# Projection phase: the sum-of-squares and normalisation of the input tiles moved one tile further ahead on ScalarE and VectorE

A Trainium2 kernel in raw Bass, reviewed for correctness before it was run.

## The reference

~~~python
import math
import jax, jax.numpy as jnp
from jax import lax
import numpy as np
D_MODEL = 1024
BATCH = 1
SEQ = 2048
DEPTH = 1
PL_DIM = 256
MIX_WIDTH = D_MODEL
DIFF_WIDTH = MIX_WIDTH // 2
RWKV_WIDTH = MIX_WIDTH - DIFF_WIDTH
DIFF_HEAD_DIM = 64
DIFF_HEADS = DIFF_WIDTH // (2 * DIFF_HEAD_DIM)
RWKV_HEAD = 64
RWKV_HEADS = RWKV_WIDTH // RWKV_HEAD
D_DECAY_LORA = 64
D_AAA_LORA = 64
D_GATE_LORA = 160
IN_COLS = 3 * DIFF_WIDTH + 3 * RWKV_WIDTH
ROPE_THETA = 10000.0
Q_BLOCK = 128
NORM_EPS = 1e-6
SUBLN_EPS = 1e-5
GN_EPS = 64e-5
N_GROUPS = 4
EXPERTS_PER_GROUP = 8
N_EXPERTS = N_GROUPS * EXPERTS_PER_GROUP
TOP_K = 2
D_EXPERT = 512
MOE_BLOCK = 128
MAX_POS_OFFSET = 1024
kernel_name = "hymba_diffattn_rwkv7_hmoe_block"
def rms_norm(x, g, eps=NORM_EPS):
    xf = x.astype(jnp.float32)
    y = xf * lax.rsqrt(jnp.mean(xf * xf, axis=-1, keepdims=True) + eps)
    return (y * g.astype(jnp.float32)).astype(x.dtype)
def token_shift(z):
    return jnp.pad(z, ((0, 0), (1, 0), (0, 0)))[:, :-1]
def rope_tables(positions):
    half = DIFF_HEAD_DIM // 2
    inv_freq = ROPE_THETA ** (-jnp.arange(half, dtype=jnp.float32) / half)
    ang = positions.astype(jnp.float32)[..., None] * inv_freq
    return jnp.cos(ang), jnp.sin(ang)
def apply_rope(t, cos, sin):
    c = cos[:, :, None, None, :]
    s = sin[:, :, None, None, :]
    t1, t2 = jnp.split(t.astype(jnp.float32), 2, axis=-1)
    return jnp.concatenate([t1 * c - t2 * s, t2 * c + t1 * s], axis=-1).astype(t.dtype)
def diff_attention(q, k, v, lam, out_g, lam_init):
    B, S = q.shape[0], q.shape[1]
    scale = DIFF_HEAD_DIM ** -0.5
    outs = []
    for start in range(0, S, Q_BLOCK):
        end = start + Q_BLOCK
        qb = q[:, start:end]
        kb = k[:, :end]
        vb = v[:, :end]
        s = jnp.einsum('bqhmd,bkhmd->bhmqk', qb, kb,
                       preferred_element_type=jnp.float32) * scale
        causal = jnp.arange(start, end)[:, None] >= jnp.arange(end)[None, :]
        s = jnp.where(causal, s, -jnp.inf)
        prob = jax.nn.softmax(s, axis=-1)
        attn = prob[:, :, 0] - lam * prob[:, :, 1]
        outs.append(jnp.einsum('bhqk,bkhe->bqhe', attn.astype(v.dtype), vb))
    o = jnp.concatenate(outs, axis=1)
    o = rms_norm(o, out_g, SUBLN_EPS) * (1.0 - lam_init)
    return o.reshape(B, S, DIFF_WIDTH)
def rwkv7_scan(r, w, k, v, a, b):
    B, S, H, N = r.shape
    def step(state, inp):
        r_t, w_t, k_t, v_t, a_t, b_t = inp
        sa = jnp.einsum('bhvk,bhk->bhv', state, a_t)
        state = (state * w_t[:, :, None, :] + sa[..., None] * b_t[:, :, None, :]
                 + v_t[..., None] * k_t[:, :, None, :])
        y = jnp.einsum('bhvk,bhk->bhv', state, r_t)
        return state, y
    xs = tuple(jnp.moveaxis(t, 1, 0) for t in (r, w, k, v, a, b))
    s0 = jnp.zeros((B, H, N, N), jnp.float32)
    _, y = lax.scan(step, s0, xs)
    return jnp.moveaxis(y, 0, 1)
def rwkv7_time_mix(h, zr, zk, zv, mu_rkv, mu_wag, w0, w1, w2, a0, a1, a2,
                   g1, g2, k_k, k_a, r_k, gn_w, gn_b):
    B, S, _ = h.shape
    H, N = RWKV_HEADS, RWKV_HEAD
    f32 = jnp.float32
    r = zr + (token_shift(zr) - zr) * mu_rkv[0]
    k = zk + (token_shift(zk) - zk) * mu_rkv[1]
    v = zv + (token_shift(zv) - zv) * mu_rkv[2]
    dh = token_shift(h) - h
    xw = h + dh * mu_wag[0]
    xa = h + dh * mu_wag[1]
    xg = h + dh * mu_wag[2]
    w_log = -jax.nn.softplus(-(w0 + jnp.tanh(xw @ w1) @ w2).astype(f32)) - 0.5
    decay = jnp.exp(-jnp.exp(w_log))
    a = jax.nn.sigmoid((a0 + (xa @ a1) @ a2).astype(f32))
    g = (jax.nn.sigmoid(xg @ g1) @ g2).astype(f32)
    def heads(t):
        return t.reshape(B, S, H, N).astype(f32)
    r, k, v, decay, a = heads(r), heads(k), heads(v), heads(decay), heads(a)
    kk = k * k_k.reshape(H, N).astype(f32)
    kk = kk * lax.rsqrt(jnp.maximum(jnp.sum(kk * kk, axis=-1, keepdims=True), 1e-24))
    k = k * (1.0 + (a - 1.0) * k_a.reshape(H, N).astype(f32))
    y = rwkv7_scan(r, decay, k, v, -kk, kk * a)
    mu = jnp.mean(y, axis=-1, keepdims=True)
    var = jnp.mean(jnp.square(y - mu), axis=-1, keepdims=True)
    y = ((y - mu) * lax.rsqrt(var + GN_EPS)).reshape(B, S, H * N)
    y = y * gn_w.astype(f32) + gn_b.astype(f32)
    bonus = jnp.sum(r * k * r_k.astype(f32), axis=-1, keepdims=True) * v
    y = y + bonus.reshape(B, S, H * N)
    return (y * g).astype(h.dtype)
def hier_moe(h, w_group, w_expert_router, w_gate, w_up, w_down):
    B, S, D = h.shape
    T = B * S
    xt = h.reshape(T, D)
    g_logits = (xt @ w_group).astype(jnp.float32)
    g_prob = jax.nn.softmax(g_logits, axis=-1)
    g_sel = jnp.argmax(g_logits, axis=-1)
    g_w = jnp.take_along_axis(g_prob, g_sel[:, None], axis=1)[:, 0]
    e_logits_all = jnp.einsum('td,gde->tge', xt, w_expert_router).astype(jnp.float32)
    e_logits = jnp.take_along_axis(e_logits_all, g_sel[:, None, None], axis=1)[:, 0]
    top_v, top_i = lax.top_k(e_logits, TOP_K)
    e_w = jax.nn.softmax(top_v, axis=-1) * g_w[:, None]
    expert_id = g_sel[:, None].astype(jnp.int32) * EXPERTS_PER_GROUP + top_i.astype(jnp.int32)
    A = T * TOP_K
    flat_e = expert_id.reshape(A)
    flat_tok = jnp.repeat(jnp.arange(T, dtype=jnp.int32), TOP_K)
    flat_w = e_w.reshape(A)
    order = jnp.argsort(flat_e)
    se = flat_e[order]
    counts = jnp.bincount(flat_e, length=N_EXPERTS)
    starts = jnp.cumsum(counts) - counts
    pcounts = (counts + MOE_BLOCK - 1) // MOE_BLOCK * MOE_BLOCK
    pends = jnp.cumsum(pcounts)
    pstarts = pends - pcounts
    dest = pstarts[se] + (jnp.arange(A) - starts[se])
    n_blocks = -(-A // MOE_BLOCK) + N_EXPERTS
    P = n_blocks * MOE_BLOCK
    buf_tok = jnp.full((P,), T, jnp.int32).at[dest].set(flat_tok[order])
    buf_w = jnp.zeros((P,), jnp.float32).at[dest].set(flat_w[order])
    block_e = jnp.minimum(
        jnp.searchsorted(pends, jnp.arange(n_blocks) * MOE_BLOCK, side='right'),
        N_EXPERTS - 1).astype(jnp.int32)
    x_pad = jnp.concatenate([xt, jnp.zeros((1, D), xt.dtype)], axis=0)
    xb = x_pad[buf_tok].reshape(n_blocks, MOE_BLOCK, D)
    def expert_block(args):
        xblk, e = args
        return (jax.nn.silu(xblk @ w_gate[e]) * (xblk @ w_up[e])) @ w_down[e]
    yb = lax.map(expert_block, (xb, block_e)).reshape(P, D)
    yb = yb.astype(jnp.float32) * buf_w[:, None]
    y = jax.ops.segment_sum(yb, buf_tok, num_segments=T + 1)[:T]
    return y.astype(h.dtype).reshape(B, S, D)
def setup_inputs(seed: int = 0) -> dict:
    key = jax.random.key(seed)
    ks = iter(jax.random.split(key, 48))
    L, D = DEPTH, D_MODEL
    def nrm(shape, scale):
        return jax.random.normal(next(ks), shape, jnp.float32) * scale
    def gain(shape):
        return 1.0 + nrm(shape, 0.02)
    def unif(shape):
        return jax.random.uniform(next(ks), shape, jnp.float32)
    x = nrm((BATCH, SEQ, D), 1.0)
    p = nrm((DEPTH, BATCH, SEQ, PL_DIM), 1.0)
    positions = (jnp.arange(SEQ, dtype=jnp.int32)[None, :]
                 + jax.random.randint(next(ks), (BATCH, 1), 0, MAX_POS_OFFSET, dtype=jnp.int32))
    return {
        "x": x,
        "p": p,
        "positions": positions,
        "attn_norm_g": gain((L, D)),
        "w_in": nrm((L, D, IN_COLS), D ** -0.5),
        "q_norm_g": gain((L, DIFF_HEAD_DIM)),
        "k_norm_g": gain((L, DIFF_HEAD_DIM)),
        "lambda_q1": nrm((L, DIFF_HEAD_DIM), 0.1),
        "lambda_k1": nrm((L, DIFF_HEAD_DIM), 0.1),
        "lambda_q2": nrm((L, DIFF_HEAD_DIM), 0.1),
        "lambda_k2": nrm((L, DIFF_HEAD_DIM), 0.1),
        "diff_out_g": gain((L, 2 * DIFF_HEAD_DIM)),
        "mu_rkv": unif((L, 3, RWKV_WIDTH)),
        "mu_wag": unif((L, 3, D)),
        "w0": jnp.linspace(-6.0, -1.0, RWKV_WIDTH, dtype=jnp.float32)[None, :] + nrm((L, RWKV_WIDTH), 0.1),
        "w_lora_a": nrm((L, D, D_DECAY_LORA), D ** -0.5),
        "w_lora_b": nrm((L, D_DECAY_LORA, RWKV_WIDTH), 0.1 * D_DECAY_LORA ** -0.5),
        "a0": nrm((L, RWKV_WIDTH), 0.1),
        "a_lora_a": nrm((L, D, D_AAA_LORA), D ** -0.5),
        "a_lora_b": nrm((L, D_AAA_LORA, RWKV_WIDTH), 0.5 * D_AAA_LORA ** -0.5),
        "g_lora_a": nrm((L, D, D_GATE_LORA), D ** -0.5),
        "g_lora_b": nrm((L, D_GATE_LORA, RWKV_WIDTH), D_GATE_LORA ** -0.5),
        "k_k": 0.85 + nrm((L, RWKV_WIDTH), 0.02),
        "k_a": 1.0 + nrm((L, RWKV_WIDTH), 0.02),
        "r_k": nrm((L, RWKV_HEADS, RWKV_HEAD), 0.1),
        "gn_w": gain((L, RWKV_WIDTH)),
        "gn_b": nrm((L, RWKV_WIDTH), 0.02),
        "w_out": nrm((L, MIX_WIDTH, D), MIX_WIDTH ** -0.5),
        "moe_norm_g": gain((L, D)),
        "w_group": nrm((L, D, N_GROUPS), D ** -0.5),
        "w_expert_router": nrm((L, N_GROUPS, D, EXPERTS_PER_GROUP), D ** -0.5),
        "w_gate": nrm((L, N_EXPERTS, D, D_EXPERT), D ** -0.5),
        "w_up": nrm((L, N_EXPERTS, D, D_EXPERT), D ** -0.5),
        "w_down": nrm((L, N_EXPERTS, D_EXPERT, D), D_EXPERT ** -0.5),
        "w_pl": nrm((L, PL_DIM, D), PL_DIM ** -0.5),
        "pl_norm_g": gain((L, D)),
        "pl_gate_norm_g": gain((L, D)),
        "w_pl_gate": nrm((L, D, D), D ** -0.5),
    }
def reference(x, p, positions, attn_norm_g, w_in, q_norm_g, k_norm_g, lambda_q1, lambda_k1,
              lambda_q2, lambda_k2, diff_out_g, mu_rkv, mu_wag, w0, w_lora_a, w_lora_b, a0,
              a_lora_a, a_lora_b, g_lora_a, g_lora_b, k_k, k_a, r_k, gn_w, gn_b, w_out,
              moe_norm_g, w_group, w_expert_router, w_gate, w_up, w_down, w_pl, pl_norm_g,
              pl_gate_norm_g, w_pl_gate):
    B, S, _ = x.shape
    cos, sin = rope_tables(positions)
    split_at = [DIFF_WIDTH, 2 * DIFF_WIDTH, 3 * DIFF_WIDTH,
                3 * DIFF_WIDTH + RWKV_WIDTH, 3 * DIFF_WIDTH + 2 * RWKV_WIDTH]
    for i in range(DEPTH):
        lam_init = 0.8 - 0.6 * math.exp(-0.3 * i)
        hn = rms_norm(x, attn_norm_g[i])
        z = hn @ w_in[i]
        dq, dk, dv, zr, zk, zv = jnp.split(z, split_at, axis=-1)
        q = apply_rope(rms_norm(dq.reshape(B, S, DIFF_HEADS, 2, DIFF_HEAD_DIM), q_norm_g[i]), cos, sin)
        k = apply_rope(rms_norm(dk.reshape(B, S, DIFF_HEADS, 2, DIFF_HEAD_DIM), k_norm_g[i]), cos, sin)
        v = dv.reshape(B, S, DIFF_HEADS, 2 * DIFF_HEAD_DIM)
        lam = (jnp.exp(jnp.sum(lambda_q1[i].astype(jnp.float32) * lambda_k1[i].astype(jnp.float32)))
               - jnp.exp(jnp.sum(lambda_q2[i].astype(jnp.float32) * lambda_k2[i].astype(jnp.float32)))
               + lam_init)
        o_diff = diff_attention(q, k, v, lam, diff_out_g[i], lam_init)
        o_rwkv = rwkv7_time_mix(hn, zr, zk, zv, mu_rkv[i], mu_wag[i], w0[i], w_lora_a[i],
                                w_lora_b[i], a0[i], a_lora_a[i], a_lora_b[i], g_lora_a[i],
                                g_lora_b[i], k_k[i], k_a[i], r_k[i], gn_w[i], gn_b[i])
        x = x + jnp.concatenate([o_diff, o_rwkv], axis=-1) @ w_out[i]
        x = x + hier_moe(rms_norm(x, moe_norm_g[i]), w_group[i], w_expert_router[i],
                         w_gate[i], w_up[i], w_down[i])
        gate = jax.nn.sigmoid(rms_norm(x, pl_gate_norm_g[i]) @ w_pl_gate[i])
        x = x + rms_norm(p[i] @ w_pl[i], pl_norm_g[i]) * gate
    return x
_drawn_inputs = setup_inputs
def setup_inputs(seed=0):
    import zlib
    import numpy as np
    out = dict(_drawn_inputs(seed))
    spreads = {}
    factors = {'q_norm_g': 2.943,
     'k_norm_g': 2.819,
     'lambda_q2': 4.537,
     'lambda_k2': 8.0,
     'diff_out_g': 9.477,
     'w_lora_a': 7.415,
     'w_lora_b': 7.273,
     'k_k': 23.039,
     'k_a': 4.166,
     'gn_w': 14.055,
     'gn_b': 16.136,
     'pl_norm_g': 24.354,
     'pl_gate_norm_g': 22.543,
     'lambda_q1': 8.0,
     'lambda_k1': 8.0,
     'moe_norm_g': 4.365}
    for name, (base, spread) in spreads.items():
        noise = np.random.default_rng([zlib.crc32(name.encode()), seed]).standard_normal(out[name].shape)
        drawn = base * np.exp(spread * noise) if base else spread * noise
        out[name] = __import__('jax').numpy.asarray(drawn.astype(out[name].dtype))
    for name, factor in factors.items():
        out[name] = (out[name] * factor).astype(out[name].dtype)
    return out
~~~

## The kernel before

This version passed the check below.

Parts that the change does not touch are left out, as marked.

~~~python
import math
from contextlib import ExitStack, nullcontext
import numpy as np
import concourse.bass as bass
from concourse import mybir
F32 = mybir.dt.float32
I32 = mybir.dt.int32
BF16 = mybir.dt.bfloat16
U32 = mybir.dt.uint32
ALU = mybir.AluOpType
ACT = mybir.ActivationFunctionType
AX = mybir.AxisListType
P = 128
SEQ, D = 2048, 1024
TILES = SEQ // P
KD = D // P
QKV = 1536
RW = 512
NORM_EPS = 1e-6
R_W, R_A, R_G = 64, 64, 160
R_ALL = R_W + R_A + R_G
DH = 64
ROPE_THETA = 10000.0
ROUND = 1.5 * 2.0 ** 23
TWO_PI = (6.28125, 1.9350051879882812e-03, 3.019916050561733e-07)
BANK = 512
F32R = mybir.dt.float32r
PARTS = ((0, 0), (0, 1), (1, 0))
W_PASSES = ((3,), (0, 1), (2,), (4, 5))
W_ORDER = (3, 0, 1, 2, 4, 5)
W_SLOT = (1, 2, 0, 0, 1, 2)
W_PIECES = 4
Z_STAGES = 4
def phase_project(nc, t, ident):
    KP = KD // W_PIECES
# ... lines 36 to 47 left out
    Z = {key: n for n, key in enumerate(order)}
    NAMES = (("zr",), ("q", "k"), ("v",), ("zk", "zv"))
    BANKS = 4
    def by_scalar(key):
        return key[0] in ("g", "q") or (key[0] == "v" and key[1] % 2 == 0)
    ACT_EV = {key: n + 1 for n, key in enumerate(k for k in order if by_scalar(k))}
    DVE_EV = {key: n + 1 for n, key in enumerate(k for k in order if not by_scalar(k))}
    MIXED = ("zr", "zk", "zv")
    STAGED = {key: n for n, key in enumerate((name + part, i) for name, i in order if name not in ("q", "k")
# ... lines 57 to 59 left out
    with ExitStack() as ctx:
        sb = lambda n, s, d=F32: ctx.enter_context(nc.sbuf_tensor(n, s, d))
        sems = []
        def sem(name):
            sems.append(t["semctx"].enter_context(nc.semaphore(name)))
            return sems[-1]
        ps = lambda n, s: ctx.enter_context(nc.psum_tensor(n, s, F32))
# ... lines 67 to 248 left out
                for name in ("zk", "zk_past", "zv", "zv_past"):
                    store((name, i))
            for s in range(Z_STAGES):
                sp.wait_ge(out_dma[s], 16 * sum(n % Z_STAGES == s for n in STAGED.values()))
            sp.wait_ge(qT_out, 16 * TILES)
            sp.wait_ge(kT_out, 16 * TILES)
        @block.gpsimd
        def _(pool):
            for n, v in enumerate((1.0 / D, 1.0 / DH, NORM_EPS, -0.5)):
                pool.memset(pw[:, n, :], v)
            pool.memset(hT[1][:, :, P:P + 1], 0.0).then_inc(s_zero, 1)
            for n in range(DH // 2):
                pool.memset(freq[:, n:n + 1], float(ROPE_THETA ** (np.float32(-n) / np.float32(DH // 2))))
            pool.memset(half_pi[:], math.pi / 2).then_inc(s_const, 1)
            pool.drain()
            def rsqrt(out, sums, mean):
                n = out.shape[1]
                pool.tensor_tensor(ms[:, 0:n], sums, pw[:, mean, 0:n], ALU.mult)
                pool.drain()
                pool.tensor_tensor(ms[:, 0:n], ms[:, 0:n], pw[:, 2, 0:n], ALU.add)
                pool.drain()
                return pool.tensor_tensor(out, ms[:, 0:n], pw[:, 3, 0:n], ALU.pow)
            for i in range(TILES):
                pool.wait_ge(ss_done, i + 1)
                rsqrt(rstd[:, i % 2:i % 2 + 1], ss[:, i % 2:i % 2 + 1], 0).then_inc(rstd_done, 1)
                pool.drain()
            for i in range(TILES):
                pool.wait_ge(qss_done, i + 1)
                rsqrt(qrs[:], qss[:], 1).then_inc(qrs_done, 1)
                pool.drain()
        @block.scalar
        def _(act):
            def split(n):
                c, k = piece(n)
                act.wait_ge(w_raw[n % W_PIECES], 16 * (n // W_PIECES + 1))
                if n >= 3 * W_PIECES:
                    act.wait_ge(z_done, Z[("zr", TILES - 1) if c == 2 else ("k", TILES - 1)] + 1)
                nc.scalar.copy(w_part(c, 0)[:, k, :].bitcast(F32R), landing(n)).then_inc(w_high, 1)
            def square(i):
                act.wait_ge(x_in[i % 2], 16 * (i // 2 + 1))
                nc.scalar.activation(junk[:], x_sb[i % 2][:], ACT.Square, accum_out=ss[:, i % 2:i % 2 + 1]).then_inc(ss_done, 1)
            def raw(i):
                s = i % 2
                act.wait_ge(hT_psum, i + 1)
                nc.scalar.copy(hT[s][:, 0:4, 1:P + 1], pT[:, 0, :].rearrange("p (k n) -> p k n", k=4))
                nc.scalar.copy(hT[s][:, 0:4, 0:1], hT[1 - s][:, 0:4, P:P + 1]).then_inc(hTa, 1)
            def high(i):
                act.wait_ge(hTa, i + 1)
                act.wait_ge(hTd, i + 1)
                if i >= 3:
                    act.wait_ge(z_done, read_until(i - 3))
                    act.wait_ge(stash[i % 3], 16 * (i // 3))
                nc.scalar.copy(hs[i % 3][:, 0, :, :].bitcast(F32R), hT[i % 2][:]).then_inc(h_high, 1)
            def lora_mid(i):
                act.wait_ge(l1_done, i + 1)
                act.wait_ge(l1T_psum, i)
                act.wait_ge(ss_done, min(i + 2, TILES))
                several = lambda a, n, c: (l1[:, a:a + n * c].rearrange("p (n c) -> p n c", n=n), [P, n, c])
                for (out, shape), a, op in ((several(0, 2, R_W), 0, ACT.Tanh), (several(P, 2, R_A), R_W, ACT.Copy), (several(3 * P, 3, G1), 2 * P, ACT.Sigmoid)):
                    nc.scalar.activation(out, pL[:, a:a + shape[2]].unsqueeze(1).broadcast_to(shape), op)
                nc.scalar.activation(l1[:, 2 * P:3 * P], pL[:, P:2 * P], ACT.Sigmoid).then_inc(l1_act, 1)
            def evac(key):
                act.wait_ge(z_done, Z[key] + 1)
                wait_free_stage(act, key)
                n = STAGED[key]
                nc.scalar.copy(stage[n % Z_STAGES][:], pZ[:, Z[key] % BANKS, :]).then_inc(ev_act, 1)
                act.wait_ge(ev_act, ACT_EV[key])
                act.sem_inc(staged[n % Z_STAGES], 1)
            def lora_out(i):
                for name in ("w", "a"):
                    n = STAGED[(name, i)]
                    act.wait_ge(ev_dve, DVE_EV[(name, i)])
                    nc.scalar.activation(stage[n % Z_STAGES][:], stage[n % Z_STAGES][:], ACT.Sigmoid).then_inc(staged[n % Z_STAGES], 1)
                evac(("g", i))
            def l1_high_part(i):
                act.wait_ge(l1T_psum, i + 1)
                if i >= 1:
                    act.wait_ge(z_done, Z[("g", i - 1)] + 1)
                nc.scalar.copy(l1T[:, 0:3, :].bitcast(F32R), pLT[:, 0:3 * P].rearrange("p (k n) -> p k n", k=3))
                nc.scalar.copy(mid[5][0:R_W, :], pLT[0:R_W, 0:P])
                nc.scalar.copy(mid[6][R_W:P, :], pLT[R_W:P, P:2 * P])
                nc.scalar.copy(mid[3][0:3 * G1, :], pLT[0:3 * G1, 3 * P:4 * P]).then_inc(l1_high, 1)
            def split_out():
                act.wait_ge(s_lw, 8 * 16)
                nc.scalar.copy(w_rep, w_raw_out)
                nc.scalar.copy(a_rep, a_raw_out)
                nc.scalar.copy(g0_high, g0_raw)
                nc.scalar.copy(g1_pack[0:3 * G1, :], g1_raw)
                off = ident[3 * G1:P, :].unsqueeze(1).broadcast_to([P - 3 * G1, 4, P])
                nc.scalar.activation(g1_pack[3 * G1:P, :].rearrange("p (k n) -> p k n", k=4), off, ACT.Copy, scale=0.0)
                for n, rows in ((3, slice(3 * G1, P)), (5, slice(R_W, P)), (6, slice(0, R_W))):
                    last = nc.scalar.activation(mid[n][rows, :], ident[rows, :], ACT.Copy, scale=0.0)
                last.then_inc(lw_high, 1)
            act.wait_ge(s_zero, 1)
            square(0)
            raw(0)
            high(0)
            for n in range(W_PIECES):
                split(n)
            for i in range(TILES):
                if i + 1 < TILES:
                    square(i + 1)
                if i == 0:
                    act.wait_ge(s_wl_rdy, 1)
                    nc.scalar.copy(wl_parts[0], wl[:]).then_inc(wl_h, 1)
                lora_mid(i)
                if i + 1 < TILES:
                    raw(i + 1)
                    high(i + 1)
                if i >= 1:
                    lora_out(i - 1)
                l1_high_part(i)
                if i == 0:
                    split_out()
                for n in pieces_after(0, i):
                    split(n)
            lora_out(TILES - 1)
            for n in range(2 * W_PIECES, 3 * W_PIECES):
                split(n)
            act.wait_ge(s_const, 1)
            act.wait_ge(s_ang, 1)
            nc.scalar.activation(sin_t[:], ang, ACT.Sin)
            act.wait_ge(s_ang, 2)
            nc.scalar.activation(cos_t[:], turns, ACT.Sin, bias=half_pi[:], scale=-1.0).then_inc(s_trig, 1)
            def q_turned(i):
                act.wait_ge(qkT_psum, i + 1)
                act.wait_ge(qT_out, 16 * i)
                nc.scalar.copy(qkT[:, 0:4, :], pT[:, 0, :].rearrange("p (k n) -> p k n", k=4)).then_inc(qkTa, 1)
            for i in range(TILES):
                s = i % 2
                act.wait_ge(z_done, Z[("q", i)] + 1)
                if i >= 2:
                    act.wait_ge(rot_done, i - 1)
                nc.scalar.copy(qk[s][:, 0:BANK], pZ[:, Z[("q", i)] % BANKS, :]).then_inc(ev_act, 1)
                act.wait_ge(ev_act, ACT_EV[("q", i)])
                act.wait_ge(ev_dve, DVE_EV[("k", i)])
                act.wait_ge(qss_done, i)
                nc.scalar.activation(qsq[:].rearrange("p g d -> p (g d)"), qk[s], ACT.Square).then_inc(sq_done, 1)
                if i >= 1:
                    q_turned(i - 1)
                for n in pieces_after(1, i):
                    split(n)
            for i in range(TILES):
                if by_scalar(("v", i)):
                    evac(("v", i))
                if i == 0:
                    q_turned(TILES - 1)
                for n in pieces_after(2, i):
                    split(n)
        @block.vector
        def _(dve):
            def split(n):
                c, k = piece(n)
                dve.wait_ge(w_high, n + 1)
                part = lambda b: w_part(c, b)[:, k, :].bitcast(F32R)
                nc.vector.tensor_tensor(part(1), landing(n), part(0), ALU.subtract).then_inc(w_low, 1)
            def make_hn(i):
                s = i % 2
                dve.wait_ge(x_in[s], 16 * (i // 2 + 1))
                dve.wait_ge(rstd_done, i + 1)
                nc.vector.scalar_tensor_tensor(x_sb[s][:], x_sb[s][:], rstd[:, s:s + 1], gain[:], ALU.mult, ALU.mult).then_inc(hn_done, 1)
            def raw(i):
                s = i % 2
                dve.wait_ge(hT_psum, i + 1)
                nc.vector.tensor_copy(hT[s][:, 4:8, 1:P + 1], pT[:, 1, :].rearrange("p (k n) -> p k n", k=4))
                nc.vector.tensor_copy(hT[s][:, 4:8, 0:1], hT[1 - s][:, 4:8, P:P + 1]).then_inc(hTd, 1)
            def low(i):
                dve.wait_ge(h_high, i + 1)
                part = lambda k: hs[i % 3][:, k, :, :].bitcast(F32R)
                nc.vector.tensor_tensor(part(1), hT[i % 2][:], part(0), ALU.subtract).then_inc(h_low, 1)
            def evac(key):
                n = STAGED[key]
                dve.wait_ge(z_done, Z[key] + 1)
                wait_free_stage(dve, key)
                bank = pZ[:, Z[key] % BANKS, :]
                if key[0] in ("w", "a"):
                    nc.vector.tensor_tensor(stage[n % Z_STAGES][:], bank, bias[:, ("w", "a").index(key[0]), :], ALU.add).then_inc(ev_dve, 1)
                else:
                    nc.vector.tensor_copy(stage[n % Z_STAGES][:], bank).then_inc(ev_dve, 1)
                    dve.wait_ge(ev_dve, DVE_EV[key])
                    dve.sem_inc(staged[n % Z_STAGES], 1)
            def evac_mixed(name, i):
                now, past = STAGED[(name, i)], STAGED[(name + "_past", i)]
                bank = pZ[:, Z[(name, i)] % BANKS, :]
                dve.wait_ge(z_done, Z[(name, i)] + 1)
                wait_free_stage(dve, (name + "_past", i))
                nc.vector.tensor_tensor(stage[past % Z_STAGES][:], bank, mixes[name], ALU.mult)
                wait_free_stage(dve, (name, i))
                dve.drain()
                nc.vector.tensor_tensor(stage[now % Z_STAGES][:], bank, stage[past % Z_STAGES][:], ALU.subtract).then_inc(ev_dve, 1)
                dve.wait_ge(ev_dve, DVE_EV[(name, i)])
                dve.sem_inc(staged[past % Z_STAGES], 1)
                dve.sem_inc(staged[now % Z_STAGES], 1)
            def mix_lora():
                dve.wait_ge(s_mu, 3 * 16)
                dve.wait_ge(s_lora, 3 * 16)
                for k in range(KD):
                    for m, (a, b) in enumerate(((0, R_W), (R_W, R_W + R_A), (R_W + R_A, R_ALL))):
                        nc.vector.tensor_scalar(wl[:, k, 1, a:b], wl[:, k, 0, a:b], mu[:, m, k:k + 1], None, ALU.mult)
                dve.drain()
                nc.vector.tensor_tensor(wl[:, :, 0, :], wl[:, :, 0, :], wl[:, :, 1, :], ALU.subtract).then_inc(s_wl_rdy, 1)
            def angles():
                dve.wait_ge(s_pos, 16)
                dve.wait_ge(s_const, 1)
                nc.vector.tensor_copy(pos_f[:], pos_i[:])
                dve.drain()
                shape = [P, TILES, DH // 2]
                nc.vector.tensor_tensor(ang, pos_f[:].unsqueeze(2).broadcast_to(shape), freq[:].unsqueeze(1).broadcast_to(shape), ALU.mult)
                dve.drain()
                nc.vector.tensor_scalar(turns, ang, 1.0 / (2 * math.pi), ROUND, ALU.mult, ALU.add)
                dve.drain()
                nc.vector.tensor_scalar(turns, turns, ROUND, None, ALU.subtract)
                for part in TWO_PI:
                    dve.drain()
                    nc.vector.scalar_tensor_tensor(ang, turns, -part, ang, ALU.mult, ALU.add)
                dve.drain()
                nc.vector.tensor_scalar(ang, ang, math.pi, -math.pi, ALU.min, ALU.max).then_inc(s_ang, 1)
                dve.drain()
                nc.vector.scalar_tensor_tensor(turns, ang, -1.0, ang, ALU.mult, ALU.max).then_inc(s_ang, 1)
                dve.wait_ge(s_qk, 32)
                nc.vector.tensor_scalar(qk_g[:, 0, :], qk_g[:, 0, :], float(DH) ** -0.5, None, ALU.mult)
            def l1_low_part(i):
                dve.wait_ge(l1_high, i + 1)
                nc.vector.tensor_tensor(mid[0][R_W:P, :], pLT[R_W:P, 0:P], mid[0][R_W:P, :], ALU.subtract)
                nc.vector.tensor_tensor(mid[1][0:R_W, :], pLT[0:R_W, P:2 * P], mid[1][0:R_W, :], ALU.subtract)
                nc.vector.tensor_tensor(mid[4], pLT[:, 2 * P:3 * P], mid[2], ALU.subtract)
                nc.vector.tensor_tensor(mid[3][G1:2 * G1, :], pLT[G1:2 * G1, 3 * P:4 * P], mid[3][G1:2 * G1, :], ALU.subtract).then_inc(l1T_sb, 1)
            def split_out():
                dve.wait_ge(lw_high, 1)
                nc.vector.tensor_tensor(wa_low[0:R_W, :], w_raw_out[0:R_W, :], w_rep[0:R_W, :], ALU.subtract)
                nc.vector.tensor_tensor(wa_low[R_W:P, :], a_raw_out[R_W:P, :], a_rep[R_W:P, :], ALU.subtract)
                nc.vector.tensor_tensor(g0_low, g0_raw, g0_high, ALU.subtract)
                r = slice(2 * G1, 3 * G1)
                nc.vector.tensor_tensor(g1_pack[r, :], g1_raw[r, :], g1_pack[r, :], ALU.subtract).then_inc(lw_low, 1)
            dve.wait_ge(s_gain, 16)
            dve.wait_ge(s_zero, 1)
            make_hn(0)
            raw(0)
            low(0)
            for n in range(W_PIECES):
                split(n)
            mix_lora()
            for i in range(TILES):
                if i + 1 < TILES:
                    make_hn(i + 1)
                if i == 0:
                    dve.wait_ge(s_mu_r, 16)
                    evac_mixed("zr", 0)
                if i + 1 < TILES:
                    raw(i + 1)
                    low(i + 1)
                if i == 0:
                    dve.wait_ge(wl_h, 1)
                    dve.wait_ge(l1_done, 1)
                    for n in range(4):
                        k = slice(n * KD // 4, (n + 1) * KD // 4)
                        nc.vector.tensor_tensor(wl_parts[1][:, k], wl[:, k], wl_parts[0][:, k], ALU.subtract).then_inc(wl_l, 1)
                if i >= 1:
                    evac_mixed("zr", i)
                if i >= 1:
                    evac(("w", i - 1))
                    evac(("a", i - 1))
                l1_low_part(i)
                if i == 0:
                    split_out()
                    dve.wait_ge(s_out, 2 * 16)
                for n in pieces_after(0, i):
                    split(n)
            evac(("w", TILES - 1))
            evac(("a", TILES - 1))
            for n in range(2 * W_PIECES, 3 * W_PIECES):
                split(n)
            angles()
            dve.wait_ge(s_trig, 1)
            def k_turned(i):
                dve.wait_ge(qkT_psum, i + 1)
                dve.wait_ge(kT_out, 16 * i)
                nc.vector.tensor_copy(qkT[:, 4:8, :], pT[:, 1, :].rearrange("p (k n) -> p k n", k=4)).then_inc(qkTd, 1)
            def rotate(i):
                s, h = i % 2, DH // 2
                q3 = qn[s].rearrange("p (g d) -> p g d", d=DH)
                dve.wait_ge(ev_act, ACT_EV[("q", i)])
                if i >= 2:
                    dve.wait_ge(qkT_psum, i - 1)
                nc.vector.tensor_tensor(qn[s].rearrange("p (a g d) -> p a g d", a=2, d=DH), qk[s].rearrange("p (a g d) -> p a g d", a=2, d=DH),
                                        qk_g[:].unsqueeze(2).broadcast_to([P, 2, 8, DH]), ALU.mult)
                dve.drain()
                half = [P, 32, h]
                flat = lambda x: x.rearrange("p g (h d) -> p (g h) d", h=2)
                nc.vector.tensor_tensor(flat(by_cos[:]), flat(q3), cos_t[:, i:i + 1, :].broadcast_to(half), ALU.mult)
                nc.vector.tensor_tensor(flat(by_sin[:]), flat(q3), sin_t[:, i:i + 1, :].broadcast_to(half), ALU.mult)
                dve.wait_ge(sq_done, i + 1)
                nc.vector.tensor_reduce(qss[:], qsq[:], AX.X, ALU.add).then_inc(qss_done, 1)
                dve.drain()
                nc.vector.tensor_tensor(q3[:, :, 0:h], by_cos[:, :, 0:h], by_sin[:, :, h:DH], ALU.subtract)
                nc.vector.tensor_tensor(q3[:, :, h:DH], by_cos[:, :, h:DH], by_sin[:, :, 0:h], ALU.add)
                if i >= 1:
                    k_turned(i - 1)
                dve.drain()
                dve.wait_ge(qrs_done, i + 1)
                nc.vector.tensor_tensor(q3, q3, qrs[:].unsqueeze(2).broadcast_to([P, 16, DH]), ALU.mult).then_inc(rot_done, 1)
            for i in range(TILES):
                dve.wait_ge(z_done, Z[("k", i)] + 1)
                nc.vector.tensor_copy(qk[i % 2][:, BANK:D], pZ[:, Z[("k", i)] % BANKS, :]).then_inc(ev_dve, 1)
                dve.wait_ge(ev_dve, DVE_EV[("k", i)])
                rotate(i)
                for n in pieces_after(1, i):
                    split(n)
            for i in range(TILES):
                if not by_scalar(("v", i)):
                    evac(("v", i))
                if i == 0:
                    k_turned(TILES - 1)
                for n in pieces_after(2, i):
                    split(n)
            dve.wait_ge(s_mu_kv, 32)
            for i in range(TILES):
                evac_mixed("zk", i)
                evac_mixed("zv", i)
        @block.tensor
        def _(pe):
            def transposes(i):
                pe.wait_ge(hn_done, i + 1)
                pe.wait_ge(hTa, i)
                pe.wait_ge(hTd, i)
                for k in range(KD):
                    last = nc.tensor.transpose(pT[:, k // 4, (k % 4) * P:(k % 4 + 1) * P], x_sb[i % 2][:, k * P:(k + 1) * P], ident[:])
                last.then_inc(hT_psum, 1)
            def free_bank(key):
                n = Z[key] - BANKS
                if n >= 0:
                    if by_scalar(order[n]):
                        pe.wait_ge(ev_act, ACT_EV[order[n]])
                    else:
                        pe.wait_ge(ev_dve, DVE_EV[order[n]])
                return pZ[:, Z[key] % BANKS, :]
            def chunk(p, i, name, c):
                m = p * TILES + i
                bank = free_bank((name, i))
                for k in range(KD):
                    if i == 0 and k % KP == 0:
                        pe.wait_ge(w_low, W_ORDER.index(c) * W_PIECES + k // KP + 1)
                    for a, b in PARTS:
                        h = hs[m % 3][:, a, k, 1:P + 1] if p == 0 else hs_again[m % 3][:, a, k, :]
                        last = nc.tensor.matmul(bank, h.bitcast(F32R), w_part(c, b)[:, k, :].bitcast(F32R),
                                                start=(k == 0 and a == b == 0), stop=(k == KD - 1 and a == 1))
                last.then_inc(z_done, 1)
            def lora_in(i):
                pe.wait_ge(h_low, i + 1)
                pe.wait_ge(l1_act, i)
                for k in range(KD):
                    if i == 1 and k % (KD // 4) == 0:
                        pe.wait_ge(wl_l, k // (KD // 4) + 1)
                    for shifted in (0, 1):
                        for a, b in PARTS:
                            last = nc.tensor.matmul(pL[:, 0:R_ALL], hs[i % 3][:, a, k, 1 - shifted:P + 1 - shifted].bitcast(F32R), wl_parts[b][:, k, shifted, :],
                                                    start=(k == 0 and not shifted and a == b == 0), stop=(k == KD - 1 and shifted == 1 and a == 1))
                last.then_inc(l1_done, 1)
            def lora_in_first(i):
# ... lines 608 to 668 left out
def phase_constants(nc, t, ident):
    with ExitStack() as ctx:
        s_id = t["semctx"].enter_context(nc.semaphore("C_ident"))
        s_z = t["semctx"].enter_context(nc.semaphore("C_zero_row"))
        zero = ctx.enter_context(nc.sbuf_tensor("zero_row", [1, QKV], F32))
# ... lines 674 to 685 left out
HEADS = 4
SUBLN_EPS = 1e-5
LAM_INIT = 0.8 - 0.6 * math.exp(0.0)
MASKED = -1e30
WIDE = BANK + BANK // 2
def phase_attention(nc, t, ident, ahead, spent=()):
    G = HEADS * TILES
    HEAD = [g // TILES for g in range(G)]
    ROW = [g % TILES if HEAD[g] % 2 == 0 else TILES - 1 - g % TILES for g in range(G)]
    KEYS = [(i + 1) * P for i in ROW]
    CH = [-(-w // WIDE) for w in KEYS]
    EDGE = [[(c * (KEYS[g] // P) // CH[g]) * P for c in range(CH[g] + 1)] for g in range(G)]
    W = [[EDGE[g][c + 1] - EDGE[g][c] for c in range(CH[g])] for g in range(G)]
    PAIRS = [(g, c) for g in range(G) for c in range(CH[g])]
    PAIR0 = [sum(CH[:g]) for g in range(G + 1)]
    N = len(PAIRS)
    UN = [-(-w // BANK) for w in KEYS]
    U = [[min(BANK, KEYS[g] - u * BANK) for u in range(UN[g])] for g in range(G)]
    UNIT0 = [sum(UN[:g]) for g in range(G + 1)]
    MULTI = [sum(n > 1 for n in CH[:g]) for g in range(G + 1)]
# ... lines 706 to 713 left out
    with ExitStack() as ctx:
        sb = lambda n, s, d=F32: ctx.enter_context(nc.sbuf_tensor(n, s, d))
        sem = lambda n: t["semctx"].enter_context(nc.semaphore(n))
        ps = lambda n, s: ctx.enter_context(nc.psum_tensor(n, s, F32))
# ... lines 718 to 1003 left out
HV = 8
CK = 64
DECAY = math.exp(-0.5)
GN_EPS = 64e-5
LEVELS = (1, 2, 4, 8, 16, 32)
# ... lines 1009 to 1020 left out
AB = "ab"
PE_JOBS = ["cum", "G3a", "G3b", "G1a", "G1b", "G2a", "G2b",
# ... lines 1023 to 1027 left out
PREP_JOBS = ("cum", "pc", "T0", "T1", "T2", "T3")
TAIL = ("Wa", "Wb", "MN0", "MN1", "RT0", "RT1", "Y0", "S0", "S1", "Ya", "Yb", "sqy", "s1", "yc", "s2", "yn", "ysum", "rsy", "out")
PREP = PREP_JOBS + ("P", "cumsb", "Pex", "sqk", "vcopy", "kp", "ssk", "kkn", "Ah", "Bh", "bon", "T_init", "rkv", "kk0", "rsk", "ex", "b", "Kh", "Rh", "rk", "bv")
ACT_EV = ["Tr0", "X1a", "X1b", "Wa", "Wb", "Tr1", "P", "cumsb", "X2a", "X2b", "sqk", "Tr2", "X3a", "X3b", "Y0", "Pex",
          "Tr3", "X4a", "X4b", "pc", "Tr4", "sqy", "X5a", "X5b", "T0", "T1", "T2", "T3", "Tr5", "vcopy", "D"]
DVE_EV = ["G3a", "G3b", "G1a", "G1b", "G2a", "G2b", "TX1a", "TX1b", "kp", "TX2a", "TX2b", "MN0", "MN1", "ssk", "S0", "TX3a", "TX3b",
          "bon", "RT0", "RT1", "kkn", "S1", "Ya", "Yb", "Bh", "Ah", "TX4a", "TX4b", "s1", "yc", "s2", "TX5a", "TX5b", "yn"]
POOL_EV = ["kk0", "ex", "rkv", "Rh", "rk", "rsk", "T_init", "b", "Kh", "rsy", "bv", "out"]
MAIN_JOBS = [n for n in PE_JOBS if n not in PREP_JOBS]
BANKS = 6
QUARTER = P // 4
CHUNKS = (slice(0, CK), slice(CK, 2 * CK))
# ... lines 1040 to 1047 left out
def ahead_inputs(nc, ctx, top):
    sem = lambda n: ctx.enter_context(nc.semaphore(n))
# ... lines 1050 to 1055 left out
def ahead_masks(nc, mixes, masks, ahead):
    right = lambda n, shape, d=F32: masks.enter_context(nc.sbuf_tensor(n, shape, d, side="right"))
    ahead["mix"] = [mixes.enter_context(nc.sbuf_tensor(f"d_mix{s}", [P, D], F32, side="right")) for s in range(2)]
# ... lines 1059 to 1103 left out
def phase_rwkv(nc, t, ident, ahead):
    with ExitStack() as ctx:
        sb = lambda n, s, d=F32: ctx.enter_context(nc.sbuf_tensor(n, s, d))
        sem = lambda n: t["semctx"].enter_context(nc.semaphore(n))
# ... lines 1108 to 1114 left out
        AD = two("c_AD", [P, 2, HV, DH])
# ... lines 1116 to 1119 left out
        T = two("c_T", [P, HV, CK])
        TT = two("c_TT", [P, HV, CK]); TP = sb("c_TP", [P, 4, 2, CK]); X = sb("c_X", [P, 2, 4, CK])
        WU = sb("c_WU", [P, HV, 2, DH]); RpT = sb("c_RpT", [P, 4, P]); Y0 = sb("c_Y0", [P, RW])
        MT = sb("c_MT", [P, 2, 4, DH]); NN = sb("c_NN", [P, 2, 4, DH]); St = sb("c_Stmp", [P, 4, DH])
        S = [two(f"c_S{k}", [P, 4, DH]) for k in range(2)]
        y = sb("c_y", [P, RW]); s1 = sb("c_s1", [P, HV]); s2 = sb("c_s2", [P, HV]); rsy = sb("c_rsy", [P, HV]); yo = sb("c_yo", [P, RW])
        tiny = sb("c_tiny", [P, HV])
        ps = ctx.enter_context(nc.psum_tensor("p_ring", [P, 8, BANK], F32))
        z_in = ahead["z_in"]; g_in = [sem(f"C_g_in{k}") for k in range(2)]; par = sem("C_params"); o_out = sem("C_out")
        cs_p = sem("C_zero_state"); passed = t["passed"] = sem("passed")
        PE = Events(sem("C_pe"), PE_JOBS); AC = Events(sem("C_act"), ACT_EV)
        DV = Events(sem("C_dve"), DVE_EV); PO = Events(sem("C_pool"), POOL_EV)
# ... lines 1132 to 1612 left out
GROUPS, PER_GROUP = 4, 8
EXPERTS = GROUPS * PER_GROUP
DX = 512
KX = DX // P
BLOCKS = 2 * SEQ // P + EXPERTS
SLOTS = 3
DOWN_SLOTS = 2
PRELOADED = 2
RING = 4
GRAIN = 2 * DX
LOW = -3e38
PL = 256
# ... lines 1625 to 1667 left out
def phase_out(nc, t, ident, logits, emb, ahead):
    with ExitStack() as ctx:
        sb = lambda n, s, d=F32: ctx.enter_context(nc.sbuf_tensor(n, s, d))
        sem = lambda n: t["semctx"].enter_context(nc.semaphore(n))
# ... lines 1672 to 1678 left out
        ps = lambda n, s: ctx.enter_context(nc.psum_tensor(n, s, F32))
# ... lines 1680 to 1850 left out
EARLY = 10
LATE = TILES - EARLY
def pl_order(a, b, first, second):
    return [(first, a), (first, a + 1)] + [job for i in range(a, b - 2) for job in ((second, i), (first, i + 2))] + [(second, b - 2), (second, b - 1)]
PL_JOBS = pl_order(0, EARLY, "turn", "embed") + pl_order(EARLY, TILES, "turn", "embed")
PL_TURNED = [PL_JOBS.index(("turn", i)) + 1 for i in range(TILES)]
PL_DONE = [PL_JOBS.index(("embed", i)) + 1 for i in range(TILES)]
PL_COPIES = [("w", 0)] + pl_order(0, EARLY, "split", "copy") + [("w", 1)]
PL_COPIES += [half for job in pl_order(EARLY, TILES, "split", "copy") for half in ((job, job + (1,)) if job[0] == "copy" else (job,))]
PL_SPLIT = [PL_COPIES.index(("split", i)) + 1 for i in range(TILES)]
PL_COPIED = [PL_COPIES.index(("copy", i)) + 1 for i in range(TILES)]
PL_W_HIGH = PL_COPIES.index(("w", 1)) + 1
PL_W_LOW = 1 + EARLY + 1
def phase_route(nc, t, logits, wts, dest, ids, tab, ends, order, wgu, wd, gu_in, up_in, dn_in, emb, ident, rows_of):
    with ExitStack() as ctx:
        sb = lambda n, s, d=F32: ctx.enter_context(nc.sbuf_tensor(n, s, d))
        sem = lambda n: t["semctx"].enter_context(nc.semaphore(n))
        E = EXPERTS
# ... lines 1869 to 1887 left out
        ps_i = ctx.enter_context(nc.psum_tensor("pr_ids", [P, BANK], F32))
        ps_r = ctx.enter_context(nc.psum_tensor("pr_rank", [P, BANK], F32)); ps_t = ctx.enter_context(nc.psum_tensor("pr_total", [P, BANK], F32))
        pT = [[sb(f"r_pT{s}{k}", [P, PL // P, P], F32R) for k in range(2)] for s in range(2)]
        pT_raw = [scratch[:, 6, s * PL:(s + 1) * PL] for s in range(2)]; pl_st = [emb["pl"][:, s, :] for s in range(2)]
        p_pT = ctx.enter_context(nc.psum_tensor("pr_pT", [P, 2, PL], F32)); p_pl = ctx.enter_context(nc.psum_tensor("pr_pl", [P, 2, 2, BANK], F32))
# ... lines 1893 to 2157 left out
def phase_experts(nc, t, ident, ids, tab, ends, order, wgu, wd, gu_in, up_in, dn_in, w_plg, fin, emb, rows_of, y_out):
    with ExitStack() as ctx:
        sb = lambda n, s, d=F32: ctx.enter_context(nc.sbuf_tensor(n, s, d))
        sem = lambda n: t["semctx"].enter_context(nc.semaphore(n))
        ring = [sb(f"e_w_part{k}", [P, RING, GRAIN], F32R) for k in range(2)]
        idx = rows_of["idx"]; x = rows_of["x"]; xT = [sb(f"e_xT{k}", [P, KD, P], F32R) for k in range(2)]
        sg = sb("e_silu", [P, DX]); h = sb("e_h", [P, DX]); hT = [sb(f"e_hT{k}", [P, KX, P], F32R) for k in range(2)]; y = ctx.enter_context(nc.sbuf_tensor("e_y", [P, D], F32, side="right"))
        ps = lambda n, s: ctx.enter_context(nc.psum_tensor(n, s, F32))
# ... lines 2166 to 2414 left out
def final_inputs(nc, t):
    sb = lambda n, s: t["semctx"].enter_context(nc.sbuf_tensor(n, s, F32))
    sem = lambda n: t["semctx"].enter_context(nc.semaphore(n))
# ... lines 2418 to 2423 left out
def phase_final(nc, t, ident, wq, wq_at, wts, dest, fin, emb, ends, y_out):
    with ExitStack() as ctx:
        sb = lambda n, s, d=F32: ctx.enter_context(nc.sbuf_tensor(n, s, d))
        sem = lambda n: t["semctx"].enter_context(nc.semaphore(n))
        g_gain = sb("f_gate_gain", [P, D]); p_gain = sb("f_pl_gain", [P, D])
        idx = [[sb(f"f_idx{s}{k}", [P, 1], U32) for k in range(2)] for s in range(2)]
        y = [[ctx.enter_context(nc.sbuf_tensor(f"f_y{s}{k}", [P, D], F32, side="right")) for k in range(2)] for s in range(2)]
# ... lines 2431 to 2436 left out
        ps = lambda n, s: ctx.enter_context(nc.psum_tensor(n, s, F32))
# ... lines 2438 to 2518 left out
        def _(act):
            def square(i):
                act.wait_ge(ss_done, i)
                act.wait_ge(x2_done, i + 1)
# ... lines 2523 to 2563 left out
            turned(EARLY + 5)
            square(0)
            copied(EARLY + 4)
            copy_hT(0)
            copied(EARLY + 5)
            square(1)
            square_pl(0)
            for i in range(TILES):
# ... lines 2572 to 2575 left out
                if i + 2 < TILES:
                    square(i + 2)
                if i + 1 < TILES:
                    square_pl(i + 1)
# ... lines 2580 to 2695 left out
def block_kernel(nc, a):
    with ExitStack() as ctx:
        sb = lambda n, s, d=F32: ctx.enter_context(nc.sbuf_tensor(n, s, d))
        dram = lambda n, s, d=F32: nc.dram_tensor(n, s, d).ap()
# ... lines 2700 to 2708 left out
        with ExitStack() as early:
# ... lines 2710 to 2712 left out
            logits = shared.enter_context(nc.sbuf_tensor("router_logits", [P, TILES, GROUPS + EXPERTS], F32, side="right"))
            shared.enter_context(nc.sbuf_tensor("two_sets", [P, 2 * KD * BANK], F32, side="right"))
# ... lines 2715 to 2718 left out
        with first_mix:
# ... lines 2720 to 2724 left out
            gu_in = [ctx.enter_context(nc.semaphore(f"E_gate_in{s}")) for s in range(SLOTS)]
            up_in = [ctx.enter_context(nc.semaphore(f"E_up_in{s}")) for s in range(SLOTS)]
            dn_in = [ctx.enter_context(nc.semaphore(f"E_down_in{s}")) for s in range(DOWN_SLOTS)]
# ... lines 2728 to 2733 left out
            emb["in"], emb["pe"], emb["act"], emb["low"] = (ctx.enter_context(nc.semaphore(f"PL_{n}")) for n in ("in", "pe", "act", "low"))
            emb["out"] = [ctx.enter_context(nc.semaphore(f"PL_out{k}")) for k in range(2)]
            phase_out(nc, t, ident, logits, emb, ahead)
        with ExitStack() as moe:
            with shared:
                moe.enter_context(nc.sbuf_tensor("w_gate_up_slots_1_2", [P, SLOTS - 1, 2, KD, DX], F32))
                wgu = nc.alloc_sbuf_tensor_at("w_gate_up_sb", [P, SLOTS, 2, KD, DX], F32, offset=slots_at)
                wd = moe.enter_context(nc.sbuf_tensor("w_down_sb", [P, DOWN_SLOTS, KX, D], F32))
                rows_of = {"idx": moe.enter_context(nc.sbuf_tensor("e_idx", [P, 1], U32)), "x": moe.enter_context(nc.sbuf_tensor("e_x", [P, D], F32)),
                           "idx_ready": ctx.enter_context(nc.semaphore("E_idx")), "x_in": ctx.enter_context(nc.semaphore("E_x_in"))}
                phase_route(nc, t, logits, wts, dest, ids, tab, ends, order, wgu, wd, gu_in, up_in, dn_in, emb, ident, rows_of)
            y_out = ctx.enter_context(nc.semaphore("E_y_store")); fin["p"] = ctx.enter_context(nc.sbuf_tensor("f_p", [P, LATE, PL], F32, side="right"))
            phase_experts(nc, t, ident, ids, tab, ends, order, wgu, wd, gu_in, up_in, dn_in, w_plg, fin, emb, rows_of, y_out)
        phase_final(nc, t, ident, w_plg, slots_at, wts, dest, fin, emb, ends, y_out)
INPUTS = ["x", "p", "positions", "attn_norm_g", "w_in", "q_norm_g", "k_norm_g", "lambda_q1", "lambda_k1", "lambda_q2", "lambda_k2",
# ... lines 2749 to 2751 left out
def kernel(**inputs):
# ... lines 2753 to 2758 left out
    for name in INPUTS:
        arr = _np.ascontiguousarray(inputs[name])
        arrays[f"in_{name}_dram"] = arr
        aps[name] = nc.dram_tensor(f"in_{name}_dram", arr.shape, _mybir.dt.from_np(arr.dtype), kind="ExternalInput").ap()
    aps["out"] = nc.dram_tensor("out_dram", (1, SEQ, D), F32, kind="ExternalOutput").ap()
# ... lines 2764 to 2766 left out
~~~

## The change

The first pass of the projection normalises each x tile, transposes it and feeds the zr and LoRA matmuls. The change takes the statistics (`square`) and the scaling (`make_hn`) off the top of each trip and runs them one tile earlier, in the middle of the preceding trip. The normalised tile is then ready before TensorE asks for its transposes, so the wait through ScalarE, GpSimd and VectorE hides behind the zr and LoRA work. Tile 1 is handled ahead of the loop, and trip i prepares tile i + 2.

~~~diff
--- before.py
+++ after.py
@@ -344,18 +344,19 @@
             raw(0)
             high(0)
             for n in range(W_PIECES):
                 split(n)
+            square(1)
             for i in range(TILES):
-                if i + 1 < TILES:
-                    square(i + 1)
                 if i == 0:
                     act.wait_ge(s_wl_rdy, 1)
                     nc.scalar.copy(wl_parts[0], wl[:]).then_inc(wl_h, 1)
                 lora_mid(i)
                 if i + 1 < TILES:
                     raw(i + 1)
                     high(i + 1)
+                if i + 2 < TILES:
+                    square(i + 2)
                 if i >= 1:
                     lora_out(i - 1)
                 l1_high_part(i)
                 if i == 0:
@@ -487,11 +488,10 @@
             low(0)
             for n in range(W_PIECES):
                 split(n)
             mix_lora()
+            make_hn(1)
             for i in range(TILES):
-                if i + 1 < TILES:
-                    make_hn(i + 1)
                 if i == 0:
                     dve.wait_ge(s_mu_r, 16)
                     evac_mixed("zr", 0)
                 if i + 1 < TILES:
@@ -504,8 +504,10 @@
                         k = slice(n * KD // 4, (n + 1) * KD // 4)
                         nc.vector.tensor_tensor(wl_parts[1][:, k], wl[:, k], wl_parts[0][:, k], ALU.subtract).then_inc(wl_l, 1)
                 if i >= 1:
                     evac_mixed("zr", i)
+                if i + 2 < TILES:
+                    make_hn(i + 2)
                 if i >= 1:
                     evac(("w", i - 1))
                     evac(("a", i - 1))
                 l1_low_part(i)
~~~

## The check

The check is the build for the chip, then a run in the instruction-level simulator with its race detector on. The run must end, and the outputs must be finite and agree with the reference within bounds. The ways it can end:

A. it passes
B. a data race: two accesses to the same memory (SBUF, PSUM or DRAM) that nothing orders, a PSUM bank conflict among them
C. a semaphore race: a wait that different increments can meet, or an increment or clear that is not ordered with a wait and can change what the wait sees
D. deadlock or hang: instructions wait on each other for ever, whether the build finds the cycle, the simulator stops, or the run times out
E. NaN or inf turns up in an output or on the way
F. wrong values: finite, but they differ from the reference by more than the check allows
G. a read of memory that was never written or still holds another tile's data, or an access out of bounds
H. the build refuses the kernel: no space, an operand or instruction that the hardware rules do not allow, or a check of the builder such as low-precision accumulation
I. the chip stops the program with an error

## The review, before the run

**Counts.** `square(0)` and `square(1)` come before the loop. Trips 0..13 then issue `square(2)`..`square(15)`, which makes 16 increments of `ss_done`. `make_hn` follows the same pattern, so `hn_done` also reaches 16. The wait in `lora_mid`, `min(i + 2, TILES)`, is met by squares issued in earlier trips. For i = 15 it asks for 16, and `square(15)` ran in trip 13.

**`ss` and `rstd` slots.** `square(i+2)` rewrites `ss[:, i%2]`, which GpSimd read for tile i. ScalarE has passed `raw(i+1)`, which waits for `hT_psum >= i+2`. That needs `make_hn(i+1)`, hence `rstd_done >= i+2`, so the old read is over. The same chain covers VectorE's read of `rstd[:, i%2]` in `make_hn(i)`. Safe.

**`x_sb`.** The load of tile i+2 must follow `transposes(i)`, and both `square` and `make_hn` wait on `x_in[s]` at `16 * (i // 2 + 1)`. The in-place scaling waits on `rstd_done`, so it follows the square's read. Safe.

**Cross-engine cycle.** VectorE's `make_hn(i+2)` needs `square(i+2)`. That sits behind `high(i+1)`, which needs `hTd >= i+2` from VectorE's `raw(i+1)`, earlier in the same trip. There is no loop between these engines. One risk remains in the sync queue, which is not shown. If x(i+2) is issued after the store of ("w", i-1) or ("g", i-1), ScalarE stalls in `square(i+2)` before `lora_out(i-1)` and everything stops. A prefetch gated on `hT_psum` is more likely.

**`junk` and `l1`, the least trusted place.** `lora_mid` contains `act.wait_ge(ss_done, min(i + 2, TILES))`. ScalarE increments that semaphore itself, and `lora_mid` reads neither `ss` nor `x_sb`. It reads `pL` and writes `l1`. The count is exactly the last square issued before it, clamped at the end. The only evident use of such a wait is to let the square's write of `junk` land before `l1` is written. That means the two share bytes: `l1` is about 480 to 512 columns and `junk` is 1024. SBUF is crowded in this phase, and many of its names look like views of other tensors.

Under that reading the old order was closed on both sides. `square(i+1)` came before `lora_mid(i)`, separated by the `ss_done` wait. The next `square(i+2)` came after `l1_high_part(i)`, whose `act.wait_ge(l1T_psum, i + 1)` shows TensorE had finished transposing `l1`.

The new order is `lora_mid(i)`, `raw(i+1)`, `high(i+1)`, `square(i+2)`, `lora_out(i-1)`, `l1_high_part(i)`. For i = 0, `lora_mid(0)` fills `l1`, then `square(2)` writes `junk` while the only `l1T_psum` wait passed is `>= 0`. TensorE still has to transpose `l1` for tile 0.

The waits in between are `hT_psum >= 2`, `hTa`, `hTd` and `x_in`. They order this only if TensorE turns `l1(i)` before `transposes(i+1)`. ScalarE drains `raw(i+1)`, then `lora_out(i-1)`, then `l1_high_part(i)`. That suggests TensorE runs the transposes first and turns `l1` last, to hide `lora_mid`. ScalarE's write would then be unordered against TensorE's read, and the low-rank activations would be replaced by squares. The race detector should report this before any output is compared.

**Other.** PSUM bank use, dtypes, shapes and arithmetic are unchanged. `hT`, `hs` and the stage slots keep their waits. No semaphore gains a second incrementer.

The alias is inferred because the declarations are not visible. If `junk` is separate and the load order is kind, the change passes.

Chances: A 20%, B 60%, C 2%, D 12%, E 1%, F 3%, G 1%, H 1%, I 0%.

Forecast: B

## The result

The version failed with a data race.

~~~text
RaceCondition: Single-core race (core 0)
WRITE(x_squares_74) without proper synchronization with prior op READ(lora_mid) which is PE instruction #57, but this WRITE is only synchronized with PE instructions through #56.
Prior Instruction I-3080 :  PE Matmult wait:S[A_l1T]>=0 out=[dt.float32@p_l1T_set:[[512, 128], [1, 128]]] in=[dt.float32@ident_set:[[128, 128], [1, 128]], dt.float32@lora_mid_set:[[512, 128], [1, 128]]] start_tensor_calc=True stop_tensor_calc=True is_transpose=True tile_size=(128, 128) tile_position=(0, 0) 
Current Instruction I-1055 : ACT Activation wait:S[A_x_in0]>=32 out=[dt.bfloat16@x_squares_74_set:[[1024, 128], [1, 1024]], dt.float32@sumsq_set:[[2, 128], [1, 1]]] in=[dt.float32@x_tile0_set:[[1024, 128], [1, 1024]], 0, 1, 0] func=ActivationFunctionType.Square  update:S[A_ss]++1
~~~

## The repair

A later version passed the same check. Against the failing version:

~~~diff
--- before.py
+++ after.py
@@ -349,18 +349,19 @@
             for i in range(TILES):
                 if i == 0:
                     act.wait_ge(s_wl_rdy, 1)
                     nc.scalar.copy(wl_parts[0], wl[:]).then_inc(wl_h, 1)
                 lora_mid(i)
                 if i + 1 < TILES:
                     raw(i + 1)
                     high(i + 1)
                 if i + 2 < TILES:
+                    act.wait_ge(l1T_psum, i + 1)
                     square(i + 2)
                 if i >= 1:
                     lora_out(i - 1)
                 l1_high_part(i)
                 if i == 0:
                     split_out()
                 for n in pieces_after(0, i):
                     split(n)
             lora_out(TILES - 1)
@@ -499,23 +500,23 @@
                     low(i + 1)
                 if i == 0:
                     dve.wait_ge(wl_h, 1)
                     dve.wait_ge(l1_done, 1)
                     for n in range(4):
                         k = slice(n * KD // 4, (n + 1) * KD // 4)
                         nc.vector.tensor_tensor(wl_parts[1][:, k], wl[:, k], wl_parts[0][:, k], ALU.subtract).then_inc(wl_l, 1)
                 if i >= 1:
                     evac_mixed("zr", i)
-                if i + 2 < TILES:
-                    make_hn(i + 2)
                 if i >= 1:
                     evac(("w", i - 1))
                     evac(("a", i - 1))
+                if i + 2 < TILES:
+                    make_hn(i + 2)
                 l1_low_part(i)
                 if i == 0:
                     split_out()
                     dve.wait_ge(s_out, 2 * 16)
                 for n in pieces_after(0, i):
                     split(n)
             evac(("w", TILES - 1))
             evac(("a", TILES - 1))
             for n in range(2 * W_PIECES, 3 * W_PIECES):
~~~

## Which parts matter

Each of these was run through the same check:

- only the part of the repair at lines 358 to 358 (from `square(i + 2)`) of the failing version: passed the check
- only the part of the repair at lines 508 to 509 (from `if i + 2 < TILES:`) of the failing version: failed with a data race, as before
- only the part of the repair at lines 513 to 513 (from `l1_low_part(i)`) of the failing version: failed with a data race, as before

## Why

The fault is the new place of `square(i + 2)`: after `lora_mid(i)` and before `l1_high_part(i)`, while `junk` and `l1` occupy the same memory.

The message shows the overlap. The write goes to `x_squares_74`, bf16, with a row of 1024 elements, which is 2048 bytes. The read is of `lora_mid`, fp32, with a row of 512 elements, also 2048 bytes. The checker treats them as conflicting accesses. The code matches: `square` writes `junk[:]`, and `lora_mid` fills `l1`.

The trip can be counted. The write waits on `S[A_x_in0]>=32` and reads `x_tile0`. `square(i)` waits for `16 * (i // 2 + 1)`, so 32 means tile 2 or 3, and the buffer with index 0 makes it tile 2. `square(2)` is issued in trip 0.

The events in trip 0 are these:
- `lora_mid(0)` fills `l1`.
- TensorE is to transpose `l1` into `p_l1T`. The reported read is one of those transposes. It must belong to tile 0, since ScalarE has not yet reached `lora_mid(1)`.
- ScalarE goes through `raw(1)` and `high(1)`, then issues `square(2)`.

Up to that point ScalarE's own waits on TensorE are `l1_done >= 1`, `l1T_psum >= 0` and `hT_psum >= 2`. Its wait `hTd >= 2` adds what VectorE waited for before and in its `raw(1)`: `z_done` for `("zr", 0)`, in `evac_mixed`, and `hT_psum >= 2`. The gate of the load behind `x_in` is not printed. By the checker's message, none of these says that the transposes of `l1` are over. The checker finds the write ordered through TensorE instruction #56, and the read is #57. The wait that would cover it, `act.wait_ge(l1T_psum, i + 1)`, stands in `l1_high_part(i)`, later in ScalarE's program.

Before the change, `square(i + 1)` stood at the top of trip i. It came after `l1_high_part(i - 1)`, so `l1T_psum >= i` had been waited for and the transposes of the previous tile were done. The wait on `ss_done` in `lora_mid` closed the other side, from the squares to the new contents of `l1`. The move kept that second side and lost the first.

The repair's `act.wait_ge(l1T_psum, i + 1)` before `square(i + 2)` restores it. Run alone, it passes. It is a cure: `l1_high_part` relies on the same count to read what the transposes wrote. The other direction still holds. `lora_mid(i + 1)` waits for `ss_done >= min(i + 3, TILES)`, which covers `square(i + 2)`.

Moving `make_hn(i + 2)` below the two `evac` calls has nothing to do with the race. Each half of that move, alone, fails with the race as before, and the wait passes without either. The whole move without the wait was not run. It may serve timing, since `make_hn(i + 2)` depends on a square that now starts later, but nothing shown measures that.

The declarations of `junk` and `l1` and TensorE's job order are not printed. Which instruction is #56 is therefore not settled. `hT_psum >= 2` and the `z_done` wait behind `hTd >= 2` make the transposes of tile 1 and the `zr` matmuls of tile 0 candidates.

## On a chip

Yes, it could do harm on a chip: if the Square lands before or during the transposes, TensorE reads bf16 squares as fp32 low-rank activations, and the decay, a and gate outputs come out wrong without an error. The Trainium skill's architecture page says the engines run in parallel and that unsynchronised access to the same memory is a real hazard. Whether the timing would make the two accesses meet on a given run is not shown.

## The review in hindsight

The forecast was right, and so was its reason. The deciding step was to ask why `lora_mid` waits on `ss_done` when it reads neither `ss` nor `x_sb`. That led to shared bytes between `junk` and `l1` without the declarations.

The review then set the old position of `square` against the `l1T_psum` waits and named `square(2)` in trip 0 as the first bad write. The message bears this out, through `S[A_x_in0]>=32` and `x_tile0`.

The order of TensorE's jobs was inferred from the order in which ScalarE drains them. The review marked both inferences as such. No real flaw shows. The deadlock it kept open through the sync queue did not appear in the repaired run.

## What to carry to other kernels

When an instruction moves to an earlier place in an engine's program, list the waits that stood before it at the old place and check which of them now come after it. Do this for scratch outputs too: a result nobody reads still overwrites whatever shares its bytes. A wait whose semaphore guards nothing that the function visibly reads or writes can be a sign of shared memory; where memory is shared, both directions of that sharing need an order.
